# A change to a kernel

A Trainium2 kernel in Tile for eight cores. Each change is traced through the code before it is run; then its result is given, and at the end why.

## The inputs

From the reference program:

~~~python
D_MODEL = 1024
BATCH = 1
SEQ = 512
DEPTH = 2
CHUNK = 64
Q_BLOCK = 128
MIX_WIDTH = D_MODEL
FOX_HEADS = 8
FOX_HEAD_DIM = 64
FOX_WIDTH = FOX_HEADS * FOX_HEAD_DIM
RET_HEADS = 4
RET_HEAD_DIM = 128
RET_WIDTH = RET_HEADS * RET_HEAD_DIM
IN_WIDTH = 3 * FOX_WIDTH + FOX_HEADS + 4 * RET_WIDTH
ROPE_BASE = 10000.0
N_GROUPS = 4
EXPERTS_PER_GROUP = 8
N_EXPERTS = N_GROUPS * EXPERTS_PER_GROUP
TOP_K_INNER = 2
D_EXPERT = D_MODEL // 2
DISPATCH_BLOCK = 128
RMS_EPS = 1e-6
kernel_name = 'hybrid_fox_retnet_hmoe_trunk'
_drawn_inputs = setup_float32
def setup_float32(seed: int = 0) -> dict:
    key = jax.random.key(0)
    ks = jax.random.split(key, 14)
    f32 = jnp.float32
    def nrm(k, shape, scale):
        return jax.random.normal(k, shape, f32) * scale
    return {
        'x': nrm(ks[0], (BATCH, SEQ, D_MODEL), 1.0),
        'norm_mix_w': 1.0 + nrm(ks[1], (DEPTH, D_MODEL), 0.1),
        'w_in': nrm(ks[2], (DEPTH, D_MODEL, IN_WIDTH), D_MODEL ** -0.5),
        'fox_forget_b': jax.random.uniform(ks[3], (DEPTH, FOX_HEADS), f32, 1.0, 3.0),
        'w_out': nrm(ks[4], (DEPTH, MIX_WIDTH, D_MODEL), MIX_WIDTH ** -0.5),
        'norm_ffn_w': 1.0 + nrm(ks[5], (DEPTH, D_MODEL), 0.1),
        'w_router_group': nrm(ks[6], (DEPTH, D_MODEL, N_GROUPS), D_MODEL ** -0.5),
        'b_router_group': nrm(ks[7], (DEPTH, N_GROUPS), 0.01),
        'w_router_expert': nrm(ks[8], (DEPTH, D_MODEL, N_EXPERTS), D_MODEL ** -0.5),
        'b_router_expert': nrm(ks[9], (DEPTH, N_EXPERTS), 0.01),
        'w_expert_gate': nrm(ks[10], (DEPTH, N_EXPERTS, D_MODEL, D_EXPERT), D_MODEL ** -0.5),
        'w_expert_up': nrm(ks[11], (DEPTH, N_EXPERTS, D_MODEL, D_EXPERT), D_MODEL ** -0.5),
        'w_expert_down': nrm(ks[12], (DEPTH, N_EXPERTS, D_EXPERT, D_MODEL), D_EXPERT ** -0.5),
        'norm_final_w': 1.0 + nrm(ks[13], (D_MODEL,), 0.1),
    }
def setup_float32(seed=0):
    import zlib
    import numpy as np
    out = dict(_drawn_inputs(seed))
    spreads = {}
    factors = {'b_router_group': 3.272}
    for name, (base, spread) in spreads.items():
        noise = np.random.default_rng([zlib.crc32(name.encode()), seed]).standard_normal(out[name].shape)
        drawn = base * np.exp(spread * noise) if base else spread * noise
        out[name] = __import__('jax').numpy.asarray(drawn.astype(out[name].dtype))
    for name, factor in factors.items():
        out[name] = (out[name] * factor).astype(out[name].dtype)
    return out
def setup_inputs():
    return {k: jnp.asarray(v).astype(jnp.bfloat16) for k, v in setup_float32(0).items()}
~~~

## The kernel

This version passes the check below.

~~~python
import numpy as np
import ml_dtypes
from concourse import mybir
import concourse.bass as bass
F32, BF, HF, U32 = mybir.dt.float32, mybir.dt.bfloat16, mybir.dt.float16, mybir.dt.uint32
ACT, ALU, AX = mybir.ActivationFunctionType, mybir.AluOpType, mybir.AxisListType
G8 = [list(range(8))]
EPS = 1e-6
NEG = -1e30
CAP = 56
def input_shard_spec():
    return {}
def _consts():
    P = 128
    p = np.arange(P)
    cols = {}
    cols["ident"] = np.eye(P)
    cols["m2"] = (p[:, None] % 64 == p[None, :] % 64) / 1024.0
    e = np.zeros((P, P))
    e[0, :64] = 1
    e[1, 64:] = 1
    cols["esel"] = e
    cols["iota"] = np.tile(np.arange(64), (P, 1))
    cols["ublk"] = (p[None, :] >= p[:, None]) * 0.125
    tri = np.zeros((P, P))
    for d in range(2):
        tri[:64, d * 64:(d + 1) * 64] = (np.arange(64)[:, None] < np.arange(64)[None, :])
    cols["tri"] = tri
    r = np.ones((P, 32))
    r[:, ::8] = 0
    cols["reset"] = r
    inv = 1.0 / (10000.0 ** (np.arange(64) / 64.0))
    ang = inv[:, None] * np.arange(512)[None, :]
    tab = np.stack([np.concatenate([np.cos(ang), np.cos(ang)], 0), np.concatenate([-np.sin(ang), np.sin(ang)], 0)], 1)
    off, o, arrs = {}, 0, []
    for k, v in cols.items():
        off[k] = (o, v.shape[1])
        o += v.shape[1]
        arrs.append(v)
    ch = np.concatenate(arrs, 1).astype(np.float16)
    cb = np.concatenate([np.eye(P), np.where(p[None, :] > p[:, None], NEG, 0.0)], 1).astype(np.float32).astype(ml_dtypes.bfloat16)
    D = np.zeros((4, P, 512))
    for h in range(4):
        lg = np.log(1.0 - 2.0 ** (-5.0 - h))
        l, j = p[:, None], np.arange(512)[None, :]
        ok = (l // 64 == j // 64) | (l < j)
        D[h] = np.where(ok, np.exp(lg * np.abs(j - l)), 0.0) * 128.0 ** -0.5
    return off, ch, cb, D.astype(np.float16), tab.astype(np.float16)
def kernel(tc, ins, outs):
    nc = tc.nc
    out = outs[0]
    off, ch_np, cb_np, d_np, tab_np = _consts()
    ch_d = nc.inline_tensor(ch_np, name="ch_np")
    tab_d = nc.inline_tensor(tab_np, name="tab_np")
    cb_d, d_d = nc.inline_tensor(cb_np, name="cb_np"), nc.inline_tensor(d_np, name="d_np")
    pid = nc.sync.partition_id()
    pidg = nc.gpsimd.partition_id()
    import contextlib
    st = contextlib.ExitStack()
    with st:
        cp = st.enter_context(tc.sbuf_pool(name="cp", bufs=1))
        wp = st.enter_context(tc.sbuf_pool(name="wp", bufs=1))
        ep = st.enter_context(tc.sbuf_pool(name="ep", bufs=4))
        sp_ = st.enter_context(tc.sbuf_pool(name="sp", bufs=1))
        s1p = st.enter_context(tc.sbuf_pool(name="s1p", bufs=1))
        s2 = st.enter_context(tc.sbuf_pool(name="s2", bufs=2))
        pp = st.enter_context(tc.psum_pool(name="pp", bufs=8))
        def ps(dt=F32, shape=(128, 512)):
            return pp.tile(list(shape), dt, name="ps", tag="ps")
        def bc(ap, axis, n):
            a = ap.unsqueeze(axis)
            shp = list(a.shape)
            shp[axis] = n
            return a.to_broadcast(shp)
        SYNC = mybir.DependencyInfo(mybir.DependencyClass.Sync, mybir.DependencyReason.DATA)
        def after(ins_, gate):
            if gate is not None:
                tc.add_manual_dep(ins_.ins, gate.ins.name, SYNC, reason="window")
            return ins_
        nc.scalar.preload_act_table_set("natural_log_exp_and_others")
        xob = cp.tile([128, 512], BF, name="xob")
        for h in range(2):
            nc.sync.dma_start(out=xob[h * 64:h * 64 + 64],
                              in_=ins["x"][0][bass.ds(pid * 64, 64), h * 512:(h + 1) * 512])
        ch = cp.tile([128, ch_np.shape[1]], HF, name="ch")
        nc.scalar.dma_start(out=ch[:], in_=ch_d[:, :])
        wrow = sp_.tile([2, 5, 512], BF, name="wrow", tag="b8a")
        nc.scalar.dma_start(out=wrow[:, 0:2], in_=ins["norm_mix_w"].rearrange("l (h f) -> h l f", h=2))
        nc.gpsimd.dma_start(out=wrow[:, 2:4], in_=ins["norm_ffn_w"].rearrange("l (h f) -> h l f", h=2))
        nc.gpsimd.dma_start(out=wrow[:, 4], in_=ins["norm_final_w"].rearrange("(h f) -> h f", h=2))
        WROW = {("mix", 0): 0, ("mix", 1): 1, ("ffn", 0): 2, ("ffn", 1): 3, "final": 4}
        C = {k: ch[:, o:o + n] for k, (o, n) in off.items()}
        Dt = cp.tile([128, 512], HF, name="Dt")
        tab = cp.tile([128, 2, 512], HF, name="tab")
        cb = cp.tile([128, 256], BF, name="cb")
        fbb = cp.tile([128, 2], BF, name="fbb")
        wn = cp.tile([128, 5, 512], BF, name="wn")
        wr = cp.tile([128, 2, 8, 40], BF, name="wr")
        br = cp.tile([1, 2, 40], BF, name="br")
        epsf = cp.tile([128, 1], F32, name="epsf")
        nc.gpsimd.memset(epsf[:], EPS)
        onef = cp.tile([128, 1], F32, name="onef")
        nc.gpsimd.memset(onef[:], 1.0)
        for l in range(2):
            nc.gpsimd.dma_start(out=fbb[:, l:l + 1],
                                in_=ins["fox_forget_b"][l:l + 1, bass.ds(pidg, 1)].to_broadcast([128, 1]))
        m2 = cp.tile([128, 128], F32, name="m2")
        nc.vector.tensor_copy(out=m2[:], in_=C["m2"])
        id32 = cp.tile([128, 128], F32, name="id32")
        ub32 = cp.tile([128, 128], F32, name="ub32")
        on32 = cp.tile([128, 128], F32, name="on32")
        ones = cp.tile([128, 128], HF, name="ones")
        fbf = cp.tile([128, 2], F32, name="fbf")
        qaug = cp.tile([128, 512], HF, name="qaug")
        kaug = cp.tile([128, 512], HF, name="kaug")
        spz = cp.tile([128, 2, 4], F32, name="spz")
        hl = cp.tile([128, 4, 64], HF, name="hl")
        iota4 = cp.tile([128, 64, 4], HF, name="iota4")
        aTs = [cp.tile([128, 4, 64], HF, name="aT%d" % g) for g in range(4)]
        def setup_later():
            nc.gpsimd.tensor_copy(out=id32[:], in_=C["ident"])
            nc.gpsimd.tensor_copy(out=ub32[:], in_=C["ublk"])
            nc.gpsimd.memset(on32[:], 0.125)
            nc.gpsimd.memset(ones[:], 1.0)
            nc.gpsimd.tensor_copy(out=fbf[:], in_=fbb[:])
            nc.gpsimd.memset(qaug[64:128], 8.0)
            nc.gpsimd.memset(kaug[64:128], 0.0)
            nc.gpsimd.memset(hl[:], 0.0)
            nc.gpsimd.tensor_copy(out=iota4[:], in_=bc(C["iota"], 2, 4))
            for g in range(4):
                nc.gpsimd.memset(aTs[g][:, :, CAP:64], 0.0)
            nc.gpsimd.memset(wr[:], 0.0)
            nc.gpsimd.memset(br[:], NEG)
        W = {}
        Q = []
        def q_win(l):
            w = ins["w_in"][l].rearrange("(k p) c -> p k c", p=128)
            od = pid % 2
            hh = pid // 2
            pieces = [(640, pid + 1536, 1), (384, pid * 64 + 1024, 64), (448, pid * 64 + 2568, 64),
                      (512, hh * 128 + (1 - od) * 64 + 2568, 64), (576, pid * 64 + 3080, 64),
                      (256, pid * 64, 64), (320, pid * 64 + 512, 64),
                      (0, hh * 128 + 1544, 128), (128, hh * 128 + 2056, 128)]
            def go(c, o, n):
                if c == 640:
                    W["win", l] = wp.tile([128, 8, 648], BF, name="win")
                return nc.sync.dma_start(out=W["win", l][:, :, c:c + n], in_=w[:, :, bass.ds(o, n)])
            for c, o, n in pieces:
                Q.append(lambda c=c, o=o, n=n: go(c, o, n))
        def q_wout(l):
            def go(s, v):
                if s == 0 and v == 0:
                    W["wout", l] = wp.tile([128, 8, 1024], BF, name="wout")
                return nc.sync.dma_start(out=W["wout", l][64 * s:64 * s + 64, 4 * v:4 * v + 4],
                                         in_=ins["w_out"][l][s * 512 + 256 * v:s * 512 + 256 * v + 256].rearrange("(r p) c -> p r c", p=64))
            def rows(s):
                if s == 0:
                    W["wout", l] = wp.tile([128, 8, 1024], BF, name="wout")
                return nc.sync.dma_start(out=W["wout", l][64 * s:64 * s + 64, 0], in_=ins["w_out"][l][bass.ds(pid * 64 + 512 * s, 64)])
            for s in range(2):
                if l == 0:
                    Q.append(lambda s=s: rows(s))
                else:
                    for v in range(2):
                        Q.append(lambda s=s, v=v: go(s, v))
        def q_exp(l, g, nm):
            K, N = (4, 1024) if nm == "w_expert_down" else (8, 512)
            def go(hf):
                if hf == 0:
                    W[nm, l, g] = ep.tile([128, K, N], BF, name=nm)
                src = ins[nm][l, bass.ds(pid + 8 * g, 1)].rearrange("e (p k) f -> p (e k) f" if nm == "w_expert_down" else "e (k p) f -> p (e k) f", p=128)
                if nm == "w_expert_down":
                    part = lambda ap: ap.rearrange("p k (h c f) -> p (k h) c f", h=2, c=2)[:, :, hf]
                else:
                    part = lambda ap: ap[:, hf * K // 2:(hf + 1) * K // 2]
                return nc.sync.dma_start(out=part(W[nm, l, g][:]), in_=part(src))
            return [lambda hf=hf: go(hf) for hf in range(2)]
        def q_experts(l):
            for g in range(4):
                Q.extend(q_exp(l, g, "w_expert_gate") + q_exp(l, g, "w_expert_up"))
            wd = [q_exp(l, g, "w_expert_down") for g in range(4)]
            Q.extend([wd[g][c] for c in range(2) for g in range(4)])
        def pump(n, gate=None):
            for _ in range(min(n, len(Q))):
                after(Q.pop(0)(), gate)
        def load_rest(gate):
            after(nc.sync.dma_start(out=tab[:], in_=tab_d[:, :, :]), gate)
            nc.sync.dma_start(out=cb[:], in_=cb_d[:, :])
            nc.sync.dma_start(out=Dt[:], in_=d_d[bass.ds(pid // 2, 1)].rearrange("a p f -> (a p) f"))
        def load_router(l, eng, gate):
            after(eng.dma_start(out=wr[:, l, :, 0:4], in_=ins["w_router_group"][l].rearrange("(k p) c -> p k c", p=128)), gate)
            eng.dma_start(out=wr[:, l, :, 8:40], in_=ins["w_router_expert"][l].rearrange("(k p) c -> p k c", p=128))
            if l == 0:
                eng.dma_start(out=br[:, :, 0:4], in_=ins["b_router_group"].rearrange("(a l) c -> a l c", a=1))
                eng.dma_start(out=br[:, :, 8:40], in_=ins["b_router_expert"].rearrange("(a l) c -> a l c", a=1))
        def warm(n):
            p = ps()
            return [nc.tensor.matmul(p[:], lhsT=C["ident"], rhs=bc(C["ident"], 1, 4), start=True, stop=True) for _ in range(n)]
        def rsqrt(o, i):
            t = s2.tile([128, 4], F32, name="rq")[:, 0:i.shape[1]]
            nc.scalar.activation(t, i, ACT.Ln, bias=epsf[:])
            nc.scalar.activation(o, t, ACT.Exp, scale=-0.5)
        def exchange(dsts, srcs, before=None, **kw):
            with tc.collective(replica_groups=G8, shared_outs=dsts, sems=len(dsts)) as cc:
                if before is not None:
                    before()
                incs = [cc.remote_dma_broadcast_einops(d, s, remote_sem=m, **kw) for d, s, m in zip(dsts, srcs, cc.sems)]
                for d, m, i in zip(dsts, cc.sems, incs):
                    cc.wait_inc(m, i, acquire=[d])
        def ag(dsts, srcs, pat):
            exchange(dsts, srcs, repeat=pat)
        def a2a(dsts, srcs, before=None):
            exchange(dsts, srcs, before, rearrange="R P S F -> S P R F")
        def resid(x):
            ph = [ps(F32, (128, 256)) for _ in range(2)]
            for c in range(2):
                nc.tensor.matmul(ph[c][:], lhsT=id32[:], rhs=x[:, 256 * c:256 * c + 256], start=True, stop=False, skip_group_check=True)
            return ph
        def normed(src, key, dt, name, early=0):
            jk = s1p.tile([128, 512], HF, name="jk", tag="t1")
            ssq = s1p.tile([128, 2], F32, name="ssq")
            xw = s2.tile([128, 512], F32, name="xw", tag="sw2")
            pm = ps(F32, (128, 1))
            if key == ("mix", 0):
                wn_row(0)
            for c in range(2):
                sl = slice(256 * c, 256 * c + 256)
                nc.scalar.activation(jk[:, sl], src[c][:], ACT.Square, accum_out=ssq[:, c:c + 1])
                gx = nc.vector.tensor_mul(out=xw[:, sl], in0=src[c][:], in1=wn[:, WROW[key], sl])
                if c == 0:
                    pump(early, gx)
                nc.tensor.matmul(pm[:], lhsT=m2[:], rhs=ssq[:, c:c + 1], start=(c == 0), stop=(c == 1))
            if key != "final" and key != ("mix", 0):
                warm(3)
            r = s1p.tile([128, 1], F32, name="rs")
            rsqrt(r[:], pm[:])
            hh = s1p.tile([128, 512], dt, name=name, tag="hh")
            g = nc.vector.tensor_scalar_mul(out=hh[:, 0:256], in0=xw[:, 0:256], scalar1=r[:])
            nc.scalar.activation(hh[:, 256:512], xw[:, 256:512], ACT.Copy, scale=r[:])
            return hh, g
        def keep(src):
            x = s2.tile([128, 512], F32, name="x")
            for c in range(2):
                nc.vector.tensor_copy(out=x[:, 256 * c:256 * c + 256], in_=src[c][:])
            return x
        def transposed(hh, dst):
            for a in range(2):
                pt = ps(HF, (128, 2, 2, 64))
                for j in range(2):
                    nc.tensor.transpose(pt[:, j].rearrange("p h t -> p (h t)"), hh[:, 256 * a + 128 * j:256 * a + 128 * j + 128], C["ident"])
                v = dst[:, a].rearrange("p (h j) t -> p j h t", h=2)
                if a == 0:
                    nc.vector.tensor_copy(out=v, in_=pt[:])
                else:
                    g = nc.scalar.copy(out=v, in_=pt[:])
            return g
        KF = [4 * h + 2 * a + j for a in range(2) for h in range(2) for j in range(2)]
        def mixer(l, src, x, bud):
            hh, gn = normed(src, ("mix", l), HF, "hh", bud[4])
            if x is None:
                x = keep(src)
            hTl = s1p.tile([128, 2, 4, 64], HF, name="hTl", tag="hl")
            g0 = transposed(hh, hTl[:])
            hT = sp_.tile([128, 8, 512], HF, name="hT", tag="b8c")
            ag([hT[:, 4 * a:4 * a + 4].rearrange("p k (r t) -> p k r t", r=8) for a in range(2)],
               [hTl[:, a] for a in range(2)], "R p k t -> S p k R t")
            if l == 0:
                pump(2, g0)
                load_rest(g0)
                load_router(0, nc.scalar, g0)
            if l == 0:
                for j in range(1, 5):
                    wn_row(j)
                pump(bud[0], g0)
                warm(bud[1])
            else:
                pump(bud[0], warm(bud[1])[4])
            win = W["win", l]
            fg = s1p.tile([128, 4, 65], F32, name="fg")
            vt = s1p.tile([128, 4, 192], HF, name="vt")
            pv = [ps() for _ in range(4)]
            for a in range(2):
                for i in range(4):
                    for k in range(4 * a, 4 * a + 4):
                        nc.tensor.matmul(pv[i][:, 0:257], lhsT=hT[:, k, 128 * i:128 * i + 128], rhs=win[:, KF[k], 384:641],
                                         start=(k == 0), stop=(k == 7))
                    if a == 1:
                        nc.vector.tensor_copy(out=fg[:, i], in_=pv[i][:, 192:257])
                        nc.scalar.copy(out=vt[:, i], in_=pv[i][:, 0:192])
            f = fg[:, :, 64]
            az = s1p.tile([128, 4], F32, name="az")
            mz = s1p.tile([128, 4], F32, name="mz")
            nc.scalar.activation(az[:], f, ACT.Abs, bias=fbf[:, l:l + 1])
            nc.vector.tensor_scalar(out=mz[:], in0=f, scalar1=fbf[:, l:l + 1], scalar2=0.0, op0=ALU.add, op1=ALU.min)
            ea = s1p.tile([128, 4], F32, name="ea")
            nc.scalar.activation(ea[:], az[:], ACT.Exp, scale=-1.0)
            la = s1p.tile([128, 4], F32, name="la")
            nc.scalar.activation(la[:], ea[:], ACT.Ln, bias=onef[:])
            nc.vector.tensor_sub(out=spz[:, 0], in0=la[:], in1=mz[:])
            spi = s1p.tile([128, 4], F32, name="spi")
            nc.vector.tensor_tensor_scan(out=spi[:], data0=ones[:, 0:4], data1=spz[:, 0], initial=0.0, op0=ALU.mult, op1=ALU.add)
            nc.vector.tensor_sub(out=spz[:, 1], in0=spi[:], in1=spz[:, 0])
            def proj(c, mid=None):
                ph = [ps(F32, (128, 256)) for _ in range(2)]
                for v in range(2):
                    if v == 1 and mid is not None:
                        mid()
                    for k in range(8):
                        nc.tensor.matmul(ph[v][:], lhsT=win[:, KF[k], c:c + 128], rhs=hT[:, k, 256 * v:256 * v + 256], start=(k == 0), stop=(k == 7))
                return ph
            tt = sp_.tile([128, 4, 512], HF, name="tt", tag="XT")
            def rotary(ph, i):
                sw = s2.tile([128, 512], F32, name="sw2")
                for v in range(2):
                    sl = slice(256 * v, 256 * v + 256)
                    nc.scalar.copy(out=sw[0:64, sl], in_=ph[v][64:128])
                    nc.scalar.copy(out=sw[64:128, sl], in_=ph[v][0:64])
                    nc.vector.tensor_mul(out=tt[:, 2 * i, sl], in0=ph[v][:], in1=tab[:, 0, sl])
                    nc.gpsimd.tensor_mul(out=tt[:, 2 * i + 1, sl], in0=sw[:, sl], in1=tab[:, 1, sl])
            def rot_add(i):
                rr = s2.tile([128, 512], HF, name="rr")
                for v in range(2):
                    sl = slice(256 * v, 256 * v + 256)
                    nc.vector.tensor_add(out=rr[:, sl], in0=tt[:, 2 * i, sl], in1=tt[:, 2 * i + 1, sl])
                return rr
            rotary(proj(0), 0)
            pcs = ps(F32, (128, 4))
            nc.tensor.matmul(pcs[:], lhsT=ub32[:], rhs=spz[:, 0], start=True, stop=False)
            nc.tensor.matmul(pcs[:], lhsT=on32[:], rhs=spz[:, 1], start=False, stop=True)
            nc.vector.tensor_copy(out=hl[:, :, 0], in_=pcs[:])
            nc.vector.tensor_sub(out=hl[:, :, 32], in0=pcs[:], in1=hl[:, :, 0])
            eg = s1p.tile([128, 4, 64], F32, name="eg")
            sg = s1p.tile([128, 4, 64], F32, name="sg")
            nc.scalar.activation(eg[:], fg[:, :, 0:64], ACT.Exp, scale=-1.0)
            nc.scalar.activation(eg[:], eg[:], ACT.Ln, bias=onef[:])
            nc.scalar.activation(eg[:], eg[:], ACT.Exp, scale=-1.0)
            nc.gpsimd.tensor_mul(out=sg[:], in0=eg[:], in1=fg[:, :, 0:64])
            rotary(proj(128), 1)
            rq = rot_add(0)
            pc = ps()
            def forget_rows():
                for b in range(4):
                    nc.tensor.matmul(pc[64:128, 128 * b:128 * b + 128], lhsT=hl[:, b], rhs=C["ident"], start=True, stop=True)
            pq = proj(256, forget_rows)
            nc.scalar.activation(qaug[0:64, 0:256], pq[0][0:64], ACT.Copy, scale=0.125)
            nc.scalar.copy(out=kaug[0:64, 0:256], in_=pq[0][64:128])
            nc.scalar.copy(out=kaug[64:97], in_=pc[64:97])
            rk = rot_add(1)
            nc.scalar.copy(out=kaug[0:64, 256:512], in_=pq[1][64:128])
            nc.scalar.activation(qaug[0:64, 256:512], pq[1][0:64], ACT.Copy, scale=0.125)
            mixed = s1p.tile([128, 4, 128], HF, name="mixed")
            rsum = s1p.tile([128, 4], F32, name="rsum")
            prT = sp_.tile([128, 4, 512], HF, name="prT", tag="Pm")
            sda = sp_.tile([128, 4, 512], HF, name="sda", tag="Y")
            nm = s1p.tile([128, 4], F32, name="nm")
            pTa = sp_.tile([128, 2, 512], HF, name="pTa", tag="PT")
            pTb = s1p.tile([128, 2, 512], HF, name="pTb")
            def ret_scores(i):
                n = 512 - 128 * i
                p = ps()
                nc.tensor.matmul(p[:, 0:n], lhsT=rk[:, 128 * i:128 * i + 128], rhs=rq[:, 128 * i:512], start=True, stop=True)
                nc.vector.tensor_mul(out=sda[:, i, 0:n], in0=p[:, 0:n], in1=Dt[:, 0:n])
            def fox_scores(i):
                n = 128 * (i + 1)
                p = ps()
                qs = qaug[0:97, 128 * i:128 * i + 128]
                if i:
                    nc.tensor.matmul(p[:, 0:n - 128], lhsT=qs, rhs=kaug[0:97, 0:n - 128], start=True, stop=True)
                nc.tensor.matmul(p[:, n - 128:n], lhsT=qs, rhs=kaug[0:97, n - 128:n], start=True, stop=False)
                nc.tensor.matmul(p[:, n - 128:n], lhsT=cb[:, 0:128], rhs=cb[:, 128:256], start=False, stop=True)
                nc.vector.tensor_reduce(out=nm[:, i:i + 1], in_=p[:, 0:n], axis=AX.X, op=ALU.max, negate=True)
                return lambda: nc.scalar.activation(prT[:, i, 0:n], p[:, 0:n], ACT.Exp, bias=nm[:, i:i + 1], accum_out=rsum[:, i:i + 1])
            def fox_transposes(i):
                n = 128 * (i + 1)
                pt = ps(HF, (128, 512))
                for j in range(i + 1):
                    nc.tensor.transpose(pt[:, 128 * j:128 * j + 128], prT[:, i, 128 * j:128 * j + 128], C["ident"])
                pT = (pTa if i >= 2 else pTb)[:, i % 2]
                (nc.vector.tensor_copy if i >= 2 else nc.scalar.copy)(out=pT[:, 0:n], in_=pt[:, 0:n])
                return pT
            def fox_values(i, pT):
                for j in range(i + 1):
                    nc.tensor.matmul(po[:, i], lhsT=pT[:, 128 * j:128 * j + 128], rhs=vt[:, j, 0:64], start=(j == 0), stop=(j == i))
            po = ps(F32, (128, 4, 64))
            pro = [None] * 4
            rms = s1p.tile([128, 4], F32, name="rms")
            jr = s1p.tile([128, 128], HF, name="jr")
            gated = s1p.tile([128, 4, 64], F32, name="gated", tag="eg")
            def ret_values(j):
                pro[j] = ps(F32, (128, 128))
                for i in range(j + 1):
                    nc.tensor.matmul(pro[j][:], lhsT=sda[:, i, 128 * (j - i):128 * (j - i) + 128], rhs=vt[:, i, 64:192], start=(i == 0), stop=(i == j))
                nc.scalar.activation(jr[:], pro[j][:], ACT.Square, scale=128.0 ** -0.5, accum_out=rms[:, j:j + 1])
            e1 = fox_scores(1)
            e0 = fox_scores(0)
            ret_scores(0)
            e1()
            e0()
            e3 = fox_scores(3)
            ret_scores(1)
            e2 = fox_scores(2)
            ret_scores(2)
            ret_scores(3)
            p1 = fox_transposes(1)
            p0 = fox_transposes(0)
            e3()
            e2()
            ret_values(0)
            ret_values(1)
            p3 = fox_transposes(3)
            ret_values(2)
            p2 = fox_transposes(2)
            ret_values(3)
            fox_values(1, p1)
            fox_values(0, p0)
            fox_values(3, p3)
            fox_values(2, p2)
            rsqrt(rms[:], rms[:])
            rr_ = s1p.tile([128, 4], F32, name="rrs")
            nc.vector.reciprocal(out=rr_[:], in_=rsum[:])
            for j in range(3):
                nc.vector.tensor_mul(out=gated[:, j], in0=pro[j][:, 0:64], in1=sg[:, j])
            nc.vector.tensor_tensor(out=mixed[:, :, 0:64], in0=po[:], in1=bc(rr_[:], 2, 64), op=ALU.mult)
            nc.vector.tensor_mul(out=gated[:, 3], in0=pro[3][:, 0:64], in1=sg[:, 3])
            nc.vector.tensor_tensor(out=mixed[:, :, 64:128], in0=gated[:], in1=bc(rms[:], 2, 64), op=ALU.mult)
            warm(bud[2])
            pm = ps(HF, (128, 512))
            for i in range(4):
                nc.tensor.transpose(pm[:, 128 * i:128 * i + 128], mixed[:, i], C["ident"])
            mT = s1p.tile([128, 8, 64], HF, name="mT")
            g3 = nc.vector.tensor_copy(out=mT[:].rearrange("p a b -> p (a b)"), in_=pm[:])
            if l == 0:
                wk = W["wout", 0]
                cs = sp_.tile([128, 2, 8, 256], HF, name="ws", tag="b8b")
                for c in range(2):
                    for i in range(4):
                        p = ps(F32, (128, 2, 256))
                        for r in range(2):
                            for h in range(2):
                                nc.tensor.matmul(p[64 * h:64 * h + 64, r], lhsT=mT[:, 2 * i + r], rhs=wk[:, 0, 512 * h + 256 * c:512 * h + 256 * c + 256],
                                                 start=(r == 0), stop=True, skip_group_check=True)
                        g4 = (nc.scalar.copy if i % 2 == 0 else nc.vector.tensor_copy)(out=cs[:, c, 2 * i:2 * i + 2], in_=p[:])
                return reduce_scatter(cs, x, bud[3], g4, 4)
            mr = s1p.tile([128, 8, 64], HF, name="mr")
            a2a([mr[:]], [mT[:]])
            pump(bud[3], g3)
            pw = resid(x)
            warm(4)
            wout = W["wout", l]
            for c in range(2):
                for r in range(8):
                    for h in range(2):
                        nc.tensor.matmul(pw[c][64 * h:64 * h + 64], lhsT=mr[:, r], rhs=wout[:, r, 512 * h + 256 * c:512 * h + 256 * c + 256],
                                         start=False, stop=(r == 7), skip_group_check=True)
            return pw
        def reduce_scatter(cs, x, n, gate, nwarm, before=None, late=0):
            cr = sp_.tile([128, 2, 8, 256], HF, name="cr", tag="b8c")
            a2a([cr[:, c] for c in range(2)], [cs[:, c] for c in range(2)], before)
            pump(n, gate)
            p = resid(x)
            pump(late, warm(nwarm)[0])
            for c in range(2):
                for R in range(8):
                    nc.tensor.matmul(p[c][:], lhsT=C["ident"], rhs=cr[:, c, R], start=False, stop=(R == 7), skip_group_check=True)
            return p
        def overflow(l, every, cs, wov):
            hTa = [sp_.tile([128, 4, 512], HF, name="hTa%d" % h, tag=t) for h, t in enumerate(("Y", "Pm"))]
            for R in range(8):
                pt = ps(HF, (128, 4, 2, 64))
                for j in range(4):
                    nc.tensor.transpose(pt[:, j].rearrange("p h t -> p (h t)"), every[:, R, 128 * j:128 * j + 128], C["ident"])
                for h in range(2):
                    nc.vector.tensor_copy(out=hTa[h][:, :, 64 * R:64 * R + 64], in_=pt[:, :, h])
            with tc.For_i(0, 4, 1) as g:
                with tc.For_i(0, 4, 1) as mm:
                    wgu = sp_.tile([128, 2, 8, 128], BF, name="wgu", tag="XT")
                    wda = sp_.tile([128, 1024], BF, name="wda", tag="PT")
                    for w, nm in enumerate(("w_expert_gate", "w_expert_up")):
                        src = ins[nm][l, bass.ds(pid + 8 * g, 1)].rearrange("e (k p) f -> p (e k) f", p=128)
                        nc.sync.dma_start(out=wgu[:, w], in_=src[:, :, bass.ds(mm * 128, 128)])
                    src = ins["w_expert_down"][l, bass.ds(pid + 8 * g, 1)].rearrange("e f c -> (e f) c")
                    nc.sync.dma_start(out=wda[:, 0:1024], in_=src[bass.ds(mm * 128, 128)])
                    pgu = [ps(), ps()]
                    for w in range(2):
                        for k in range(8):
                            nc.tensor.matmul(pgu[w][:], lhsT=wgu[:, w, k], rhs=hTa[k // 4][:, k % 4], start=(k == 0), stop=(k == 7))
                    th = s2.tile([128, 512], F32, name="tho", tag="sw2")
                    nc.scalar.activation(th[:], pgu[0][:], ACT.Exp, scale=-1.0)
                    nc.scalar.activation(th[:], th[:], ACT.Ln, bias=onef[:])
                    nc.scalar.activation(th[:], th[:], ACT.Exp, scale=-1.0)
                    nc.vector.tensor_mul(out=th[:], in0=th[:], in1=pgu[0][:])
                    aT = s2.tile([128, 512], HF, name="aTo", tag="rr")
                    nc.vector.tensor_mul(out=aT[:], in0=th[:], in1=pgu[1][:])
                    wog = s1p.tile([128, 8], F32, name="wog")
                    nc.vector.tensor_copy(out=wog[:], in_=wov[:, bass.ds(g, 1)].rearrange("p a r -> p (a r)"))
                    for R in range(8):
                        p = ps()
                        for h in range(2):
                            nc.tensor.matmul(p[64 * h:64 * h + 64], lhsT=aT[:, 64 * R:64 * R + 64], rhs=wda[:, 512 * h:512 * h + 512], start=True, stop=True)
                        po = s2.tile([128, 2, 256], F32, name="po", tag="sw2")
                        nc.vector.tensor_scalar_mul(out=po[:], in0=p[:].rearrange("p (c f) -> p c f", c=2), scalar1=wog[:, R:R + 1])
                        nc.gpsimd.tensor_add(out=cs[:, :, R], in0=cs[:, :, R], in1=po[:])
        def moe(l, src, bud):
            hh, gn = normed(src, ("ffn", l), HF, "hh")
            x = keep(src)
            every = sp_.tile([128, 8, 512], HF, name="every", tag="b8a")
            ag([every[:]], [hh[:]], "R p f -> S p R f")
            pump(bud[0], gn)
            hTb = sp_.tile([128, 2, 4, 64], HF, name="hTb", tag="XT")
            g0 = transposed(hh, hTb[:])
            pl = ps(F32, (128, 40))
            nc.tensor.matmul(pl[:], lhsT=ones[0:1, 0:128], rhs=br[0:1, l], start=True, stop=False, skip_group_check=True)
            for k in range(8):
                for d in range(2):
                    nc.tensor.matmul(pl[64 * d:64 * d + 64], lhsT=hTb[:, k // 4, k % 4], rhs=wr[:, l, KF[k]],
                                     start=False, stop=(k == 7), skip_group_check=True)
            gm = s1p.tile([128, 8], F32, name="gm")
            gi = s1p.tile([128, 8], U32, name="gi")
            nc.vector.max(out=gm[:], in_=pl[:, 0:8])
            nc.vector.max_index(out=gi[:], in_max=gm[:], in_values=pl[:, 0:8])
            gif = s1p.tile([128, 1], F32, name="gif")
            nc.vector.tensor_copy(out=gif[:], in_=gi[:, 0:1])
            oh = s1p.tile([128, 4], F32, name="oh")
            nc.vector.tensor_scalar(out=oh[:], in0=C["iota"][:, 0:4], scalar1=gif[:], scalar2=NEG, op0=ALU.not_equal, op1=ALU.mult)
            em = s1p.tile([128, 8, 4], F32, name="em")
            nc.vector.tensor_tensor(out=em[:], in0=pl[:, 8:40].rearrange("p (g e) -> p e g", g=4), in1=bc(oh[:], 1, 8), op=ALU.add)
            emf = em[:].rearrange("p e g -> p (e g)")
            ngm = s1p.tile([128, 1], F32, name="ngm")
            nc.gpsimd.tensor_scalar_mul(out=ngm[:], in0=gm[:, 0:1], scalar1=-1.0)
            ge = s1p.tile([128, 4], F32, name="ge")
            gs = s1p.tile([128, 1], F32, name="gs")
            nc.scalar.activation(ge[:], pl[:, 0:4], ACT.Exp, bias=ngm[:], accum_out=gs[:])
            e8 = s1p.tile([128, 8], F32, name="e8")
            ei = s1p.tile([128, 8], U32, name="ei")
            nc.vector.max(out=e8[:], in_=emf)
            d = s1p.tile([128, 1], F32, name="d")
            nc.vector.tensor_sub(out=d[:], in0=e8[:, 1:2], in1=e8[:, 0:1])
            ed = s1p.tile([128, 1], F32, name="ed")
            nc.scalar.activation(ed[:], d[:], ACT.Exp)
            nc.vector.max_index(out=ei[:], in_max=e8[:], in_values=emf)
            eif = s1p.tile([128, 2], F32, name="eif")
            nc.vector.tensor_copy(out=eif[:], in_=ei[:, 0:2])
            io32 = C["iota"][:, 0:32]
            k1 = s1p.tile([128, 32], F32, name="k1")
            k2 = s1p.tile([128, 32], F32, name="k2")
            nc.vector.tensor_scalar(out=k1[:], in0=io32, scalar1=eif[:, 0:1], scalar2=None, op0=ALU.is_equal)
            nc.vector.tensor_scalar(out=k2[:], in0=io32, scalar1=eif[:, 1:2], scalar2=ed[:], op0=ALU.is_equal, op1=ALU.mult)
            den = s1p.tile([128, 1], F32, name="den")
            nc.vector.scalar_tensor_tensor(out=den[:], in0=ed[:], scalar=1.0, in1=gs[:], op0=ALU.add, op1=ALU.mult)
            w1 = s1p.tile([128, 1], F32, name="w1")
            nc.vector.reciprocal(out=w1[:], in_=den[:])
            nc.vector.tensor_add(out=k1[:], in0=k1[:], in1=k2[:])
            Wt = s1p.tile([128, 8, 4], F32, name="Wt")
            g1 = nc.vector.tensor_scalar_mul(out=Wt[:].rearrange("p e g -> p (e g)"), in0=k1[:], scalar1=w1[:])
            rw = s1p.tile([128, 8, 4], F32, name="rw")
            a2a([rw[:]], [Wt[:]])
            pump(bud[1], warm(bud[2])[-1])
            m = s1p.tile([128, 4, 8], HF, name="m")
            gd = nc.vector.tensor_scalar(out=m[:].rearrange("p g r -> p r g"), in0=rw[:], scalar1=0.0, scalar2=None, op0=ALU.is_gt)
            pump(bud[3], gd)
            mf = m[:].rearrange("p g r -> p (g r)")
            inc = s1p.tile([128, 32], F32, name="inc")
            nc.vector.tensor_tensor_scan(out=inc[:], data0=C["reset"], data1=mf, initial=0.0, op0=ALU.mult, op1=ALU.add)
            exc = s1p.tile([128, 32], HF, name="exc")
            nc.vector.tensor_sub(out=exc[:], in0=inc[:], in1=mf)
            pp_ = ps(F32, (128, 32))
            nc.tensor.matmul(pp_[:], lhsT=C["tri"][0:64], rhs=mf[0:64], start=True, stop=False)
            nc.tensor.matmul(pp_[:], lhsT=ones[0:64, 0:128], rhs=exc[0:64], start=False, stop=True)
            warm(2)
            am = s1p.tile([128, 32], F32, name="am")
            nc.vector.tensor_scalar(out=am[:], in0=mf, scalar1=-1000.0, scalar2=1000.0, op0=ALU.mult, op1=ALU.add)
            pos = s1p.tile([128, 8, 4], HF, name="pos")
            posg = pos[:].rearrange("p r g -> p g r")
            gr = lambda ap: ap.rearrange("p (g r) -> p g r", g=4)
            nc.vector.tensor_add(out=posg, in0=gr(am[:]), in1=gr(pp_[:]))
            Pm = sp_.tile([128, 8, 64, 4], HF, name="Pm", tag="Pm")
            pxs = [ps(F32, (128, 2, 64, 4)) for _ in range(4)]
            def gather(R, j):
                for h in range(2):
                    nc.tensor.matmul(pxs[2 * h + j // 2][:, j % 2, 0:CAP],
                                     lhsT=every[64 * h:64 * h + 64, R, 128 * j:128 * j + 128],
                                     rhs=Pm[64 * h:64 * h + 64, R, 0:CAP], start=(R == 0 and j % 2 == 0), stop=(R == 7), skip_group_check=True)
            XT = sp_.tile([128, 8, 4, CAP], HF, name="XT", tag="XT")
            for R in range(8):
                nc.vector.tensor_tensor(out=Pm[:, R], in0=iota4[:], in1=bc(pos[:, R], 1, 64), op=ALU.is_equal)
                for j in range(2):
                    gather(R, j)
            def take(h, j, n):
                for i in range(n):
                    q = pxs[2 * h + j // 2][:, j % 2 + i, 0:CAP].rearrange("p s g -> p g s")
                    (nc.scalar.copy if h == 0 else nc.vector.tensor_copy)(out=XT[:, 4 * h + j + i], in_=q)
            take(0, 0, 2)
            take(1, 0, 2)
            for j in range(2, 4):
                for R in range(8):
                    gather(R, j)
            take(0, 2, 2)
            take(1, 2, 2)
            PT = sp_.tile([128, 2, 8, 64], HF, name="PT", tag="PT")
            for pr in range(2):
                pT = ps(HF, (128, 8, 64))
                for R in range(8):
                    for q in range(2):
                        nc.tensor.transpose(pT[64 * q:64 * q + 64, R], Pm[0:64, R, :, 2 * pr + q], C["ident"][0:64, 0:64])
                (nc.scalar.copy if pr == 0 else nc.vector.tensor_copy)(out=PT[:, pr], in_=pT[:])
            wc = s1p.tile([128, 8], F32, name="wc")
            nc.vector.reduce_sum(out=wc[:], in_=rw[:], axis=AX.X)
            wov = s1p.tile([128, 4, 8], F32, name="wov")
            nc.vector.scalar_tensor_tensor(out=wov[:], in0=posg, scalar=float(CAP), in1=rw[:].rearrange("p r g -> p g r"), op0=ALU.is_ge, op1=ALU.mult)
            ovm = s1p.tile([128, 32], HF, name="ovm")
            nc.vector.scalar_tensor_tensor(out=gr(ovm[:]), in0=posg, scalar=float(CAP), in1=gr(mf), op0=ALU.is_ge, op1=ALU.mult)
            nov = s1p.tile([1, 1], F32, name="nov")
            novi = s1p.tile([1, 1], mybir.dt.int32, name="novi")
            def count_over():
                pv = ps(F32, (1, 32))
                nc.tensor.matmul(pv[:], lhsT=ones[0:64, 0:1], rhs=ovm[0:64], start=True, stop=True)
                nc.vector.reduce_sum(out=nov[:], in_=pv[:], axis=AX.X)
                nc.vector.tensor_copy(out=novi[:], in_=nov[:])
            Y = sp_.tile([128, 2, 2, 2, 256], HF, name="Y", tag="Y")
            def gate_up(g):
                p = ps(F32, (128, 2, 4, CAP))
                for w, nm in enumerate(("w_expert_gate", "w_expert_up")):
                    for mm in range(4):
                        for k in range(8):
                            nc.tensor.matmul(p[:, w, mm], lhsT=W[nm, l, g][:, k, mm::4], rhs=XT[:, k, g],
                                             start=(k == 0), stop=(k == 7), skip_group_check=True)
                th = s2.tile([128, 4, CAP], F32, name="th", tag="sw2")
                nc.scalar.activation(th[:], p[:, 0], ACT.Exp, scale=-1.0)
                nc.scalar.activation(th[:], th[:], ACT.Ln, bias=onef[:])
                nc.scalar.activation(th[:], th[:], ACT.Exp, scale=-1.0)
                s1 = s2.tile([128, 4, CAP], F32, name="s1", tag="rr")
                nc.vector.tensor_mul(out=s1[:], in0=th[:], in1=p[:, 0])
                nc.vector.tensor_mul(out=aTs[g][:, :, 0:CAP], in0=s1[:], in1=p[:, 1])
            cs = sp_.tile([128, 2, 8, 256], HF, name="cs", tag="b8b")
            def down(pr, c):
                py = ps(F32, (128, 2, 256))
                for mm in range(4):
                    for q in range(2):
                        nc.tensor.matmul(py[64 * q:64 * q + 64], lhsT=aTs[2 * pr + q][:, mm],
                                         rhs=W["w_expert_down", l, 2 * pr + q][:, mm].rearrange("p (h c f) -> p h c f", h=2, c=2)[:, :, c],
                                         start=(mm == 0), stop=(mm == 3), skip_group_check=True)
                (nc.scalar.copy if pr == 0 else nc.vector.tensor_copy)(out=Y[:, pr, c], in_=py[:])
            pcb = {}
            def combine(c, pr, pairs=range(4)):
                for i in pairs:
                    if pr == 0:
                        pcb[c, i] = ps(F32, (128, 2, 256))
                    p = pcb[c, i]
                    for S in range(2):
                        for h in range(2):
                            nc.tensor.matmul(p[64 * h:64 * h + 64, S], lhsT=PT[:, pr, 2 * i + S], rhs=Y[:, pr, c, h],
                                             start=(pr == 0 and S == 0), stop=(pr == 1), skip_group_check=True)
                    if pr == 0:
                        continue
                    if i % 2 == 0:
                        for S in range(2):
                            gc = nc.scalar.activation(cs[:, c, 2 * i + S], p[:, S], ACT.Copy, scale=wc[:, 2 * i + S:2 * i + S + 1])
                        if c == 0 and i == 0:
                            pump(bud[4], gc)
                    else:
                        nc.vector.tensor_tensor(out=cs[:, c, 2 * i:2 * i + 2], in0=p[:], in1=bc(wc[:, 2 * i:2 * i + 2], 2, 256), op=ALU.mult)
            gate_up(0)
            count_over()
            gate_up(1)
            gate_up(2)
            down(0, 0)
            gate_up(3)
            if l == 0:
                combine(0, 0)
                down(0, 1)
                down(1, 0)
                combine(1, 0, range(2))
                combine(0, 1)
                down(1, 1)
                combine(1, 0, range(2, 4))
            else:
                down(0, 1)
                combine(0, 0)
                down(1, 0)
                down(1, 1)
                combine(0, 1)
                combine(1, 0)
            combine(1, 1)
            def rest():
                over = nc.values_load(novi[0:1, 0:1], min_val=0, max_val=2048)
                with tc.If(over > 0):
                    overflow(l, every, cs, wov)
            return reduce_scatter(cs, x, 0, None, bud[6], rest, bud[5])
        q_win(0)
        q_wout(0)
        q_experts(0)
        pump(7)
        def wn_row(j):
            p = ps()
            nc.tensor.matmul(p[:], lhsT=C["esel"][0:2], rhs=wrow[:, j], start=True, stop=True)
            nc.scalar.copy(out=wn[:, j], in_=p[:])
        setup_later()
        BUD = [
            ((11, 4, 4, 2, 0), (1, 1, 15, 16, 2, 3, 4)),
            ((13, 8, 4, 2, 0), (1, 1, 15, 99, 0, 0, 4)),
        ]
        EN = mybir.EngineType
        with tc.manual_schedule(engines={EN.PE, EN.Activation, EN.DVE, EN.SP}):
            pw = mixer(0, [xob[:, 0:256], xob[:, 256:512]], None, BUD[0][0])
            q_win(1)
            q_wout(1)
            Q.append(lambda: nc.sync.dma_start(out=wr[:, 1, :, 0:4], in_=ins["w_router_group"][1].rearrange("(k p) c -> p k c", p=128)))
            Q.append(lambda: nc.sync.dma_start(out=wr[:, 1, :, 8:40], in_=ins["w_router_expert"][1].rearrange("(k p) c -> p k c", p=128)))
            p = moe(0, pw, BUD[0][1])
            q_experts(1)
            pw = mixer(1, p, None, BUD[1][0])
            p = moe(1, pw, BUD[1][1])
            fo, _ = normed(p, "final", BF, "fo")
            fa = sp_.tile([128, 2, 8, 256], BF, name="fa", tag="b8a")
            ag([fa[:, c] for c in range(2)], [fo[:, 256 * c:256 * c + 256] for c in range(2)], "R p f -> S p R f")
            ov = out[0].rearrange("(r t) (h c f) -> c h t r f", t=64, h=2, c=2)
            for c in range(2):
                for h in range(2):
                    (nc.sync if h == 0 else nc.scalar).dma_start(out=ov[c, h], in_=fa[64 * h:64 * h + 64, c])
~~~

## The check

Each version is built for the chip and then run in the instruction-level simulator with its race detector on. The run must end, and the outputs must be finite and agree with the reference within bounds. A version can fail by a data race, a semaphore race, a deadlock, NaN or inf, wrong values, a read of memory that it has not written, or a refusal by the build. The simulator fills memory that was never written with NaN and refuses most reads of bytes that still belong to an earlier tile. Tile gives a tile its slot at its first write; tiles of one tag take their slots in the order in which the code first writes them, while other ready work may be reordered; a deadlock over slots is found when the kernel is built.

## Change 1, to the kernel above

~~~diff
--- before.py
+++ after.py
@@ -455,18 +455,18 @@
             return pw
         def reduce_scatter(cs, x, n, gate, nwarm, before=None, late=0):
             cr = sp_.tile([128, 2, 8, 256], HF, name="cr", tag="b8c")
+            p = resid(x)
+            pw = warm(nwarm)
             a2a([cr[:, c] for c in range(2)], [cs[:, c] for c in range(2)], before)
             pump(n, gate)
-            p = resid(x)
-            pump(late, warm(nwarm)[0])
+            pump(late, pw[0])
             for c in range(2):
                 for R in range(8):
                     nc.tensor.matmul(p[c][:], lhsT=C["ident"], rhs=cr[:, c, R], start=False, stop=(R == 7), skip_group_check=True)
             return p
-        def overflow(l, every, cs, wov):
+        def overflow(l, every, cs, wov, pt, pgu):
             hTa = [sp_.tile([128, 4, 512], HF, name="hTa%d" % h, tag=t) for h, t in enumerate(("Y", "Pm"))]
             for R in range(8):
-                pt = ps(HF, (128, 4, 2, 64))
                 for j in range(4):
                     nc.tensor.transpose(pt[:, j].rearrange("p h t -> p (h t)"), every[:, R, 128 * j:128 * j + 128], C["ident"])
                 for h in range(2):
@@ -480,7 +480,6 @@
                         nc.sync.dma_start(out=wgu[:, w], in_=src[:, :, bass.ds(mm * 128, 128)])
                     src = ins["w_expert_down"][l, bass.ds(pid + 8 * g, 1)].rearrange("e f c -> (e f) c")
                     nc.sync.dma_start(out=wda[:, 0:1024], in_=src[bass.ds(mm * 128, 128)])
-                    pgu = [ps(), ps()]
                     for w in range(2):
                         for k in range(8):
                             nc.tensor.matmul(pgu[w][:], lhsT=wgu[:, w, k], rhs=hTa[k // 4][:, k % 4], start=(k == 0), stop=(k == 7))
@@ -494,7 +493,7 @@
                     wog = s1p.tile([128, 8], F32, name="wog")
                     nc.vector.tensor_copy(out=wog[:], in_=wov[:, bass.ds(g, 1)].rearrange("p a r -> p (a r)"))
                     for R in range(8):
-                        p = ps()
+                        p = pgu[R % 2]
                         for h in range(2):
                             nc.tensor.matmul(p[64 * h:64 * h + 64], lhsT=aT[:, 64 * R:64 * R + 64], rhs=wda[:, 512 * h:512 * h + 512], start=True, stop=True)
                         po = s2.tile([128, 2, 256], F32, name="po", tag="sw2")
@@ -554,7 +553,7 @@
             g1 = nc.vector.tensor_scalar_mul(out=Wt[:].rearrange("p e g -> p (e g)"), in0=k1[:], scalar1=w1[:])
             rw = s1p.tile([128, 8, 4], F32, name="rw")
             a2a([rw[:]], [Wt[:]])
-            pump(bud[1], warm(bud[2])[-1])
+            pump(bud[1], warm(bud[2])[-3])
             m = s1p.tile([128, 4, 8], HF, name="m")
             gd = nc.vector.tensor_scalar(out=m[:].rearrange("p g r -> p r g"), in0=rw[:], scalar1=0.0, scalar2=None, op0=ALU.is_gt)
             pump(bud[3], gd)
@@ -665,26 +664,19 @@
             gate_up(2)
             down(0, 0)
             gate_up(3)
-            if l == 0:
-                combine(0, 0)
-                down(0, 1)
-                down(1, 0)
-                combine(1, 0, range(2))
-                combine(0, 1)
-                down(1, 1)
-                combine(1, 0, range(2, 4))
-            else:
-                down(0, 1)
-                combine(0, 0)
-                down(1, 0)
-                down(1, 1)
-                combine(0, 1)
-                combine(1, 0)
+            combine(0, 0)
+            down(0, 1)
+            down(1, 0)
+            combine(1, 0, range(2))
+            combine(0, 1)
+            down(1, 1)
+            combine(1, 0, range(2, 4))
             combine(1, 1)
             def rest():
+                banks = ps(HF, (128, 4, 2, 64)), [ps(), ps()]
                 over = nc.values_load(novi[0:1, 0:1], min_val=0, max_val=2048)
                 with tc.If(over > 0):
-                    overflow(l, every, cs, wov)
+                    overflow(l, every, cs, wov, *banks)
             return reduce_scatter(cs, x, 0, None, bud[6], rest, bud[5])
         q_win(0)
         q_wout(0)
@@ -696,8 +688,8 @@
             nc.scalar.copy(out=wn[:, j], in_=p[:])
         setup_later()
         BUD = [
-            ((11, 4, 4, 2, 0), (1, 1, 15, 16, 2, 3, 4)),
-            ((13, 8, 4, 2, 0), (1, 1, 15, 99, 0, 0, 4)),
+            ((11, 4, 4, 2, 0), (1, 1, 15, 17, 2, 3, 2)),
+            ((13, 8, 4, 3, 0), (1, 1, 14, 99, 0, 0, 2)),
         ]
         EN = mybir.EngineType
         with tc.manual_schedule(engines={EN.PE, EN.Activation, EN.DVE, EN.SP}):
~~~

### Trace

1. Hunks in order.
 - `reduce_scatter`: `resid(x)` (two `ps` tiles) and `warm(nwarm)` (one `ps` tile) move ahead of `a2a`; `pump(late, ...)` is gated on `pw[0]`.
 - `overflow`: takes `pt` and `pgu` as arguments; the per-R `pt`, the per-iteration `pgu` and the inner `p` no longer call `ps()`; `p = pgu[R % 2]`.
 - `moe`: the gate index on `warm(bud[2])` goes from -1 to -3.
 - Combine order: layer 1 takes the order of layer 0.
 - `rest`: makes `banks` before the `If`.
 - `BUD`: layer 0 moe 16 to 17 and 4 to 2; layer 1 mixer 2 to 3; layer 1 moe 15 to 14 and 4 to 2.

2. Names. `pw = warm(nwarm)` is local to `reduce_scatter`, so the `pw` of the outer scope is untouched. With `nwarm` 4 (mixer 0) or 2 (moe), `pw[0]` exists. `warm(15)[-3]` and `warm(14)[-3]` exist. `banks` is a tuple of a tile and a list, so `*banks` gives exactly `pt, pgu`, matching the six parameters.

3. Do the operands of the early `resid(x)` exist? `id32` is written in `setup_later`. `x` is written by `keep(src)` in `moe`, and by `keep` in `mixer` where `x is None`. Tag "x" has two buffers in `s2`; mixer 0 makes one, moe 0 a second, and mixer 1's reuses the first after mixer 0's `resid` has read it. An earlier read only releases it sooner.

4. Do the open accumulators survive the `If`? `p[c]` gets `start=True` from the identity matmul, then sits while the collective and the `If` run, then takes eight `start=False` matmuls. The PSUM page of the Trainium skill says a start matmul clears bits over its own 2 KiB bank and quadrants only, and a half-precision transpose does likewise. So `pt` and `pgu` would harm `p` only in the same bank. Each `ps` tile occupies a padded bank, and `p` is live until its later reader in `normed` and `keep`, so no other tile can take those two banks. The bits also hold where the branch is not taken.

5. PSUM slots for moe. Eight slots. In the layer 0 order: `combine(0, 0)` holds 4, `down(0,1)` and `down(1,0)` pass through one each, `combine(1, 0, range(2))` brings 6, `combine(0, 1)` ends the first 4 through copies on Activation and DVE, `down(1,1)` takes one, and `combine(1, 0, range(2, 4))` brings the c = 1 set to 4. The peak is 6 accumulators plus a `py`, within 8. Evacuations need only `wc` and `cs`, neither of which waits for later PE work.

6. Is the new layer 1 order right on data? `combine(0,0)` reads `Y[:,0,0]` from `down(0,0)`; `combine(1,0,...)` reads `Y[:,0,1]` from `down(0,1)`; `combine(0,1)` reads `Y[:,1,0]` from `down(1,0)`; `combine(1,1)` reads `Y[:,1,1]` from `down(1,1)`. `pcb[1, 0..3]` are all created by the two ranges before `combine(1, 1)`. All four writers come first.

7. PSUM slots for the tail. After `combine(1,1)` on PE come two `resid` tiles and one warm tile, so 4 c = 1 accumulators plus 3 is 7. The c = 1 evacuations on Activation and DVE precede the `If` in program order and wait for nothing inside it. In the `If`: `p` 2, `pt` 1, `pgu` 2, making 5 once the accumulators are gone. No cycle: PE can wait only for copies already queued ahead of the branch.

8. Does the hoisting of `banks` matter? The `ps()` calls now sit outside the `If`, but a tile gets its slot at first write, which is the first transpose for `pt` and the first gate matmul for `pgu`, inside the nested `For_i`. Could a read meet an unwritten bank? Trip g = 0, mm = 0: `pgu[0]` and `pgu[1]` are fully written, k = 0 with `start=True`, before `th` and `aT` read them. A later trip begins with the same full write. If the branch is skipped, nothing reads them. How the builder treats a tile made outside a loop and first written inside it is not printed; nothing shown forbids it.

9. Reuse inside `overflow`. `p = pgu[R % 2]`: R = 0 writes `pgu[0]`, last read by the product `th` on DVE, and by then `aT` has consumed `pgu[1]` too, since the down matmuls read `aT`. R = 2 writes `pgu[0]` again after the `po` scaling of R = 0; that is a tracked write-after-read on one tile. R = 7 ends on `pgu[1]`, and the next trip's k = 0 follows the loop's full barrier. Rows 0:64 and 64:128 are both written with `start=True`, so no stale sum. `pt` likewise: transposes for R = 1 follow both copies of R = 0. Sharing costs time, not values.

10. Queue counts. Start: 9 + 2 + 24 = 35; `pump(7)` leaves 28. Mixer 0: 2, 11, 2 leave 13, all expert pieces. Adding 9 + 4 + 2 gives 28. Moe 0: 1, 1 leave 26; 17 takes the last 11 expert pieces and 6 of `win`; 2 more make 8; `late` 3 takes the ninth `win` piece and two of `wout`. Left: two `wout`, two router. So all layer 0 experts are issued before `gate_up(0)`, and all of `win` 1 before mixer 1. Adding 24 gives 28; 13 takes those four and 9 gate/up pieces, leaving 15; 3 leaves 12; 1, 1 leave 10; 99 empties it before `gate_up`.

11. Could an earlier DMA hold SP in a cycle? The sixth `win` piece goes to a single-buffer tile whose readers were in mixer 0, finished before `gd`. `wout` 1 replaces `wout` 0, read in mixer 0. The extra gate/up piece in mixer 1 follows moe 0's last reads. None of the slots waits for an instruction placed after its DMA.

12. Gates. `pw[0]` now precedes the collective while `pump(late, pw[0])` still follows it in the code; the dependency runs forward. `[-3]` also points at an already issued matmul. An earlier gate only permits an earlier transfer; data and slot order come from the tracked accesses. The collective's semaphores, `wait_inc` and `novi` load are unchanged.

13. `cr`, tag "b8c", has its first write in the collective, now after `resid` and warm matmuls that do not touch it. `cs` is updated in the branch before the send, as `before()` still runs first.

14. Weighing: no fault traced. The riskiest new access is the accumulation onto `p[c]` across the branch, closed by its own bank, held until `normed` and `keep` read it. The remaining doubt is the builder's handling of `pgu`, made outside the branch and first written in a nested loop; a refusal or slot deadlock at the build would be the way to fail. The forecast is a pass.

Verdict before the run: it passes the check (chance of passing: 76 in 100).

### Result

The version passed the check.

## Why change 1 passed

A near version deadlocked:

~~~text
concourse.bass_interp.DeadlockException: Deadlock detected!
Tile ps_1356 (needed by I-1353, BassTileConditionalBlock from kernel.py::679) is waiting for a slot of tag 'ps' (without tag= or offset=, a tile's tag is its name) of pool 'pp' (bufs=8); only 2 of that tag's slots are held (by ps_1330, ps_1331), but this control-flow block can't start until as many are free as its body uses.
If the tiles on a line above must be live at the same time, raise bufs= for their tag or give some of them another tag.
[cut]
~~~

From that version to this one:

~~~diff
--- before.py
+++ after.py
@@ -465,8 +465,7 @@
                     nc.tensor.matmul(p[c][:], lhsT=C["ident"], rhs=cr[:, c, R], start=False, stop=(R == 7), skip_group_check=True)
             return p
-        def overflow(l, every, cs, wov):
+        def overflow(l, every, cs, wov, pt, pgu):
             hTa = [sp_.tile([128, 4, 512], HF, name="hTa%d" % h, tag=t) for h, t in enumerate(("Y", "Pm"))]
             for R in range(8):
-                pt = ps(HF, (128, 4, 2, 64))
                 for j in range(4):
                     nc.tensor.transpose(pt[:, j].rearrange("p h t -> p (h t)"), every[:, R, 128 * j:128 * j + 128], C["ident"])
@@ -482,5 +481,4 @@
                     src = ins["w_expert_down"][l, bass.ds(pid + 8 * g, 1)].rearrange("e f c -> (e f) c")
                     nc.sync.dma_start(out=wda[:, 0:1024], in_=src[bass.ds(mm * 128, 128)])
-                    pgu = [ps(), ps()]
                     for w in range(2):
                         for k in range(8):
@@ -496,5 +494,5 @@
                     nc.vector.tensor_copy(out=wog[:], in_=wov[:, bass.ds(g, 1)].rearrange("p a r -> p (a r)"))
                     for R in range(8):
-                        p = ps()
+                        p = pgu[R % 2]
                         for h in range(2):
                             nc.tensor.matmul(p[64 * h:64 * h + 64], lhsT=aT[:, 64 * R:64 * R + 64], rhs=wda[:, 512 * h:512 * h + 512], start=True, stop=True)
@@ -676,7 +674,8 @@
             combine(1, 1)
             def rest():
+                banks = ps(HF, (128, 4, 2, 64)), [ps(), ps()]
                 over = nc.values_load(novi[0:1, 0:1], min_val=0, max_val=2048)
                 with tc.If(over > 0):
-                    overflow(l, every, cs, wov)
+                    overflow(l, every, cs, wov, *banks)
             return reduce_scatter(cs, x, 0, None, bud[6], rest, bud[5])
         q_win(0)
~~~

The place that could most easily have broken is the supply of slots at `with tc.If(over > 0):`. The change moves `p = resid(x)` ahead of the collective, so two `ps` tiles are already written when the block is reached. Their last accumulation stands after it (`start=False, stop=(R == 7)`), and `normed` and `keep` read them later still.

The rule comes from the near version's message: a control-flow block "can't start until as many are free as its body uses". There the body called `ps()` for eight `pt`, two `pgu` and eight `p`, 18 tiles for eight slots, so its demand was likely all eight. `ps_1330` and `ps_1331`, likely the two `resid` tiles, left six free, and they are released only by work behind the block.

Here `banks = ps(HF, (128, 4, 2, 64)), [ps(), ps()]` makes three tiles before the `If`, and `p = pgu[R % 2]` replaces the inner allocation. The body makes no `ps` tile of its own and first writes only these three, so at most 2 + 3 = 5 of eight slots are needed. In the kernel before the change, `p = resid(x)` stood after `a2a`, so those two tiles were not held at the block.

The reuse is sound: both halves of each `pgu` bank are rewritten with `start=True`, after DVE has read it, and the transposes overwrite `pt` after both DVE copies of the R before.

On a chip. No chip run of this version is shown, and a pass in the simulator leaves that open.

The trace in hindsight. Step 7 decided it: "`p` 2, `pt` 1, `pgu` 2, making 5" recounts correctly against eight slots. 

The reason is incomplete, though. Step 7 counts tiles alive together and never says that a control-flow block waits for its whole demand before it starts. Step 9 calls the sharing of banks sound but does not see that it is what lets the build succeed. Step 14 ranks the accumulation across the branch as riskiest, where the slot demand was, although it does name a slot deadlock at the build as the way to fail.

Step 8 rested on a guess about the builder; the pass settles that a tile made outside and first written in the nested loop is accepted. Whether the run entered the branch is not printed.

To carry over. When tiles are made live across a conditional block, count them together with the slots of the same tag that the block's body takes at its first writes: by the near version's message, its block could not start until as many were free as its body uses, and two were held across it.
